# A change to a kernel

A Trainium2 kernel in raw Bass. Each change is traced through the code before it is run; then its result is given, and at the end why.

## The inputs

From the reference program:

~~~python
D_MODEL = 1024
BATCH = 1
SEQ = 1024
DEPTH = 1
DEC_BATCH = 1
DEC_SEQ = 64
PAST_LEN = 2048
CHUNK = 64
D_MIX = D_MODEL
POOL_WIDTH = D_MIX // 2
POOL_WINDOWS = (2, 4, 8, 16)
N_POOL_GROUPS = len(POOL_WINDOWS)
POOL_GROUP_W = POOL_WIDTH // N_POOL_GROUPS
POOL_HIST = max(POOL_WINDOWS) - 1
HEAD_DIM = 64
N_HEADS = (D_MIX - POOL_WIDTH) // HEAD_DIM
N_KV_HEADS = 2
GQ = N_HEADS // N_KV_HEADS
ATTN_WIDTH = N_HEADS * HEAD_DIM
KV_WIDTH = N_KV_HEADS * HEAD_DIM
IN_WIDTH = POOL_WIDTH + ATTN_WIDTH + 2 * KV_WIDTH
WINDOW = 128
PREV_CHUNKS = WINDOW // CHUNK
N_EXPERTS = 64
TOP_K = 6
N_EXPERT_GROUPS = 8
TOPK_GROUPS = 4
D_EXPERT = 256
D_SHARED = 256
ROUTED_SCALE = 2.5
EXPERT_BLOCK = 128
NORM_EPS = 1e-6
kernel_name = 'streaming_pool_swa_sink_moe'
_drawn_inputs = setup_inputs
def setup_inputs(seed: int = 0) -> dict:
    key = jax.random.key(seed)
    ks = jax.random.split(key, 24)
    def nrm(k, shape, scale):
        return jax.random.normal(k, shape, jnp.float32) * scale
    kv_rows = min(WINDOW, PAST_LEN)
    return {
        'x_prompt': nrm(ks[0], (BATCH, SEQ, D_MODEL), 1.0),
        'x_sample': nrm(ks[1], (DEC_BATCH, DEC_SEQ, D_MODEL), 1.0),
        'c_prompt': nrm(ks[2], (BATCH, D_MODEL), 1.0),
        'c_sample': nrm(ks[3], (DEC_BATCH, D_MODEL), 1.0),
        'state_pool': nrm(ks[4], (DEPTH, DEC_BATCH, POOL_HIST, POOL_WIDTH), 1.0),
        'cache_k': nrm(ks[5], (DEPTH, DEC_BATCH, kv_rows, N_KV_HEADS, HEAD_DIM), 1.0),
        'cache_v': nrm(ks[6], (DEPTH, DEC_BATCH, kv_rows, N_KV_HEADS, HEAD_DIM), 1.0),
        'w_ada': nrm(ks[7], (DEPTH, D_MODEL, 6 * D_MODEL), 0.5 * D_MODEL ** -0.5),
        'b_ada': nrm(ks[8], (DEPTH, 6 * D_MODEL), 0.02),
        'norm_gains': 1.0 + nrm(ks[9], (DEPTH, 4, D_MODEL), 0.05),
        'w_in': nrm(ks[10], (DEPTH, D_MODEL, IN_WIDTH), D_MODEL ** -0.5),
        'w_pool': nrm(ks[11], (DEPTH, N_POOL_GROUPS, POOL_GROUP_W, POOL_GROUP_W), POOL_GROUP_W ** -0.5),
        'pool_scale': 1.0 + nrm(ks[12], (DEPTH, POOL_WIDTH), 0.05),
        'attn_sinks': nrm(ks[13], (DEPTH, N_HEADS), 0.5),
        'w_out': nrm(ks[14], (DEPTH, D_MIX, D_MODEL), D_MIX ** -0.5),
        'w_router': nrm(ks[15], (DEPTH, D_MODEL, N_EXPERTS), D_MODEL ** -0.5),
        'router_bias': nrm(ks[16], (DEPTH, N_EXPERTS), 0.01),
        'w_gate': nrm(ks[17], (DEPTH, N_EXPERTS, D_MODEL, D_EXPERT), D_MODEL ** -0.5),
        'w_up': nrm(ks[18], (DEPTH, N_EXPERTS, D_MODEL, D_EXPERT), D_MODEL ** -0.5),
        'w_down': nrm(ks[19], (DEPTH, N_EXPERTS, D_EXPERT, D_MODEL), D_EXPERT ** -0.5),
        'ws_gate': nrm(ks[20], (DEPTH, D_MODEL, D_SHARED), D_MODEL ** -0.5),
        'ws_up': nrm(ks[21], (DEPTH, D_MODEL, D_SHARED), D_MODEL ** -0.5),
        'ws_down': nrm(ks[22], (DEPTH, D_SHARED, D_MODEL), D_SHARED ** -0.5),
    }
def setup_inputs(seed=0):
    import zlib
    import numpy as np
    out = dict(_drawn_inputs(seed))
    spreads = {}
    factors = {'attn_sinks': 8.0}
    for name, (base, spread) in spreads.items():
        noise = np.random.default_rng([zlib.crc32(name.encode()), seed]).standard_normal(out[name].shape)
        drawn = base * np.exp(spread * noise) if base else spread * noise
        out[name] = __import__('jax').numpy.asarray(drawn.astype(out[name].dtype))
    for name, factor in factors.items():
        out[name] = (out[name] * factor).astype(out[name].dtype)
    return out
~~~

## The kernel

This version passes the check below. Parts that the changes do not touch are left out, as marked.

~~~python
from contextlib import ExitStack
import concourse.bass as bass
from concourse import mybir
F32 = mybir.dt.float32
F32R = mybir.dt.float32r
BF16 = mybir.dt.bfloat16
I32 = mybir.dt.int32
U32 = mybir.dt.uint32
ALU = mybir.AluOpType
ACT = mybir.ActivationFunctionType
AX = mybir.AxisListType
P = 128
# ... lines 13 to 16 left out
NT = -(-N // P)
ROWS = [min(P, N - P * t) for t in range(NT)]
# ... lines 19 to 28 left out
NE, TOPK, EG, TOPG = 64, 6, 8, 4
# ... lines 30 to 54 left out
def build(nc, x_prompt, x_sample, c_prompt, c_sample, state_pool, cache_k, cache_v, w_ada, b_ada,
# ... lines 56 to 58 left out
    with ExitStack() as ctx:
# ... lines 60 to 98 left out
        ss2 = sb("ss2", [P, NT])
        r2 = sb("r2", [P, NT])
# ... lines 101 to 187 left out
        score = [g_buf(NE) for _ in range(2)]
# ... lines 189 to 206 left out
        cols = score[0][:, 0:8]
# ... lines 208 to 210 left out
        ps = ctx.enter_context(nc.psum_tensor("ps", [P, 8, 512], F32))
        def bank(b):
            return ps[:, b, :]
# ... lines 214 to 234 left out
        dchain = sem("dchain")
# ... lines 236 to 285 left out
        score_s = sem("score_s")
# ... lines 287 to 303 left out
        slots_s = sem("slots_s")
        tab_init = sem("tab_init")
        tab_st = sem("tab_st")
        route_mm = sem("route_mm")
# ... lines 308 to 311 left out
        dn_ready = sem("dn_ready")
        round_gu = sem("round_gu")
        lo_gu = sem("lo_gu")
        tabr_in = sem("tabr_in")
        idx_s = sem("idx_s")
        gathered = [sem("gathered_even"), sem("gathered_odd")]
        xt_mm = sem("xt_mm")
        xt_s = sem("xt_s")
        xtl_s = sem("xtl_s")
        gu_mm = sem("gu_mm")
        silu_s = sem("silu_s")
        act_s = sem("act_s")
        at_mm = sem("at_mm")
        at_s = sem("at_s")
        slot_col = sem("slot_col")
        dn_mm = sem("dn_mm")
        yw_s = sem("yw_s")
        added = sem("added")
        y_in = [sem(f"y_in{t}") for t in range(NT)]
        fin_ss = sem("fin_ss")
        fin_ms = sem("fin_ms")
        fin_sq = sem("fin_sq")
        fin_g = sem("fin_g")
        fin_s = [sem("fin_even"), sem("fin_odd")]
        def chained(eng, s):
            n = [0]
            def link(ins):
                n[0] += 1
                ins.then_inc(s, 1)
                eng.wait_ge(s, n[0])
            return link
        def rows_of(prompt, sample, t):
            return prompt[0, P * t:P * (t + 1), :] if t < SEQ // P else sample[0, :, :]
        ada_view = w_ada[0].rearrange("(k p) n -> p k n", p=P)
        gate_v = w_gate[0].rearrange("e (p k) n -> e p (k n)", k=KD)
        up_v = w_up[0].rearrange("e (p k) n -> e p (k n)", k=KD)
        down_v = w_down[0].rearrange("e (k p) n -> e p k n", p=P)
        groups = []
        for ct in range(NG):
            for a, n_ in THIRDS:
                groups.append(("ct", ct, a, n_))
        N_U = len(groups)
        for g in range(3):
            groups.append(("v", g, 0, 0))
        N_V = len(groups)
        for ct in range(NG, 9):
            for a, n_ in THIRDS:
                groups.append(("ct", ct, a, n_))
        N_PROJ = len(groups)
        for g in range(NG):
            for a, n_ in BLOCKS:
                groups.append(("pool", g, a, n_))
        VECS = [(2, 0, 1), (3, 2, None), (4, 1, 2), (5, 3, 3)]
        LAST_U = N_V + 10
        ROWS_AT = [6, N_U, N_V + 3, N_V + 9]
        def evac_group(eng, n, kind, c, a, n_):
            src = bank(n % 4)
            def copy(out, in_):
                return eng.activation(out, in_, ACT.Copy)
            if kind == "v":
                if c < 2:
                    return copy(vt[:, 4 * c:4 * c + 4, :], src.rearrange("p (t n) -> p t n", t=4))
                return copy(vt[0:DEC, 9, :], src[0:DEC, 0:KV])
            if kind == "pool":
                out, sc = hT[:, c, a:a + n_], colv[:, 96 + c:97 + c]
                return eng.activation(out, src[:, 0:n_], ACT.Copy, scale=sc)
            m = min(n_, SEQ - a)
            if c < NG:
                if m < n_:
                    copy(u[:, c, US + HIST:UL], src[:, m:n_])
                return copy(u[:, c, HIST + a:HIST + a + m], src[:, 0:m])
            if c < 8:
                return copy(q[:, a // CHUNK:(a + n_) // CHUNK, c - 4, :],
                            src[:, 0:n_].rearrange("p (c n) -> p c n", n=CHUNK))
            if m < n_:
                copy(kT[:, SEQ + WIN:KL], src[:, m:n_])
# ... lines 388 to 395 stand in the diff
            return raw[m][:, bass.ds(((e + 1) & (RING - 1)) * WSLOT, MAT)]
        def lo_of(e, m, n=1):
            return lor[:, bass.ds(((e + 1) & (RING - 1)) * WSLOT + m * MAT, n * MAT)]
        def hi_of(e, m, n=1):
            if m == 2:
                return hi_dn[:, bass.ds(((e + 1) & (HIS - 1)) * WSLOT, MAT)]
            return hi_gu[:, bass.ds(((e + 1) & (HIS - 1)) * WSLOT + m * MAT, n * MAT)]
        def split_rest(eng, e, m):
            return eng.tensor_tensor(lo_of(e, m), raw_of(e, m), hi_of(e, m).bitcast(F32), ALU.subtract)
        def raw_at(m, s):
            return raw[m][:, s * WSLOT:s * WSLOT + MAT]
        def sh_raw(m):
            return raw_at(m, 3)
        def sh_lo(m):
            return lor[:, 3 * WSLOT + m * MAT:3 * WSLOT + (m + 1) * MAT]
        def sh_hi(m):
            return hi_dn[:, 0:MAT] if m == 2 else hi_gu[:, m * MAT:(m + 1) * MAT]
        LAST_GROUPS = [(0, 1), (1, 3), (3, 6), (6, NT)]
        def tiles(eng, tile, last):
            with eng.Fori(0, NE // 2 - 1) as p:
                tile(p * 2 + 1, 1)
                tile(p * 2 + 2, 0)
            with eng.Fori(0, GROUPS) as g:
                with eng.If(g * GROUP + (NE - 1) <= last):
                    with eng.Fori(0, GROUP // 2) as p:
                        for odd in (1, 0):
                            i = g * GROUP + p * 2 + (NE - odd)
                            with eng.If(i <= last):
                                tile(i, odd)
        def last_tile(eng, last, step):
            for odd in range(2):
                with eng.If((last & 1) == odd):
                    step(last, odd)
        block = ctx.enter_context(nc.Block())
        @block.sync
        def _(sp):
            sp.dma_start(stg[0:48, :], b_ada[0].rearrange("(r n) -> r n", n=P)).then_inc(small_in, 16)
            sp.dma_start(stg[48:80, :], norm_gains[0].rearrange("g (r n) -> (g r) n", n=P)).then_inc(small_in, 16)
            sp.dma_start(stg[80:88, :], c_prompt[0].rearrange("(r n) -> r n", n=P)).then_inc(small_in, 16)
            sp.dma_start(stg[88:96, :], c_sample[0].rearrange("(r n) -> r n", n=P)).then_inc(small_in, 16)
            sp.dma_start(stg[96:100, :], pool_scale[0].rearrange("(r n) -> r n", n=P)).then_inc(small_in, 16)
            for b in range(4):
                sp.dma_start(ada[b], ada_view[:, :, 512 * b:512 * (b + 1)]).then_inc(ada_in[b], 16)
            for t in range(NT):
                sp.dma_start(xb[t][0:ROWS[t], :], rows_of(x_prompt, x_sample, t)).then_inc(x_in[t], 16)
            w_in_v = w_in[0].rearrange("(k p) n -> p k n", p=P)
            sp.dma_start(w1[:, :, 0:PW], w_in_v[:, :, 0:PW]).then_inc(w_in_s[0], 16)
            sp.dma_start(w1[:, :, INW - KV:INW], w_in_v[:, :, INW - KV:INW]).then_inc(w_in_s[1], 16)
            sp.dma_start(w1[:, :, PW:INW - KV], w_in_v[:, :, PW:INW - KV]).then_inc(w_in_s[2], 16)
            sp.wait_ge(ada_mm, 4)
            sp.dma_start(wpool, w_pool[0].rearrange("g c d -> c g d")).then_inc(wpool_s, 16)
            sp.dma_start(vt[:, 8, :], cache_v[0, 0].rearrange("s h d -> s (h d)")).then_inc(vodd_s, 16)
            sp.wait_ge(rstd_s, 3)
            for i, (v, kind, gain_row) in enumerate(VECS):
                if i >= 1:
                    sp.wait_ge(row_s, 2 * i)
                sp.dma_start(brow, b_ada[0:1, D * v:D * (v + 1)].to_broadcast([P, D])).then_inc(bg_in, 16)
                if gain_row is not None:
                    sp.dma_start(grow, norm_gains[0, gain_row:gain_row + 1, :].to_broadcast([P, D])).then_inc(bg_in, 16)
                for k in range(KD):
                    m = KD * i + k
                    if m >= PIECES:
                        sp.wait_ge(acc_s, 2 * (m - PIECES + 1))
                    sp.dma_start(piece[m % PIECES], ada_view[:, k, D * v:D * (v + 1)]).then_inc(piece_in[m % PIECES], 16)
            sp.wait_ge(ev_s, N_V)
            sp.dma_start(vodd[0:64, 0:8, :], vt[64:128, 0:8, :]).then_inc(vodd_s, 16)
            sp.dma_start(vodd[64:128, 0:7, :], vt[0:64, 1:8, :]).then_inc(vodd_s, 16)
            sp.dma_start(v_p[0, 0].rearrange("s h d -> s (h d)"), vt[:, 7, :]).then_inc(stored, 16)
            sp.dma_start(v_s[0, 0, DEC:WIN].rearrange("s h d -> s (h d)"), vt[0:DEC, 9, :]).then_inc(stored, 16)
            sp.wait_ge(proj_mm, N_PROJ)
            sp.dma_start(wo[:, 0:NG, :], w_out[0, 0:PW].rearrange("(k p) n -> p k n", p=P)).then_inc(w_out_s, 16)
            for h in range(2):
                src = w_out[0, PW + 256 * h:PW + 256 * (h + 1)].rearrange("(j d) n -> d j n", d=HD)
                sp.dma_start(wo[64 * h:64 * h + 64, NG:NG + NJ, :], src).then_inc(w_out_s, 16)
            def load_gate_up(g, s):
                for m, v in enumerate((gate_v, up_v)):
# ... lines 472 to 562 left out
        def _(pool):
# ... lines 564 to 608 left out
            for t in range(NT):
                r, c = slice(0, ROWS[t]), t // (SEQ // P)
                if t >= LAG:
                    pool.wait_ge(slots_s, t - LAG + 1)
# ... lines 613 to 625 left out
            for t in range(NT - LAG, NT):
                pool.wait_ge(slots_s, t + 1)
# ... lines 628 to 643 left out
            pool.wait_ge(slots_s, NT + 1)
# ... lines 645 to 674 left out
        def _(act):
# ... lines 676 to 691 left out
            def roots(g):
                act.wait_ge(ms_s, g + 2)
                act.activation(rstd[:, 3 * g:3 * g + 3], ss[:, 3 * g:3 * g + 3], ACT.Sqrt).then_inc(sq_s, 1)
# ... lines 695 to 700 left out
            act.wait_ge(sq_s, 1)
            squares(1)
            roots(1)
            act.wait_ge(sq_s, 2)
            squares(2)
            row_copy(3)
            roots(2)
            act.wait_ge(tab_init, 16)
            for t in ACT_TILES:
                act.wait_ge(ht_mm, t + 1)
                act.activation(hT[:, :, P * t:P * (t + 1)], xt_ps(t), ACT.Copy).then_inc(hta_s, 1)
            act.wait_ge(mods_s, 1)
            act.wait_ge(ht_s, NT - len(ACT_TILES))
            act.wait_ge(hta_s, len(ACT_TILES))
            for k in range(DVE_K, KD):
                for c, n in enumerate((slice(0, SEQ), slice(SEQ, N))):
                    ins = act.activation(hT[:, k, n], hT[:, k, n], ACT.Identity, scale=a1[:, k, c:c + 1], bias=mods[:, k, c:c + 1])
                ins.then_inc(hma_s, 1)
            for n, (kind, c, a, n_) in enumerate(groups):
                act.wait_ge(proj_mm, n + 1)
                evac_group(act, n, kind, c, a, n_).then_inc(ev_s, 1)
                if n == N_PROJ - 1:
                    act.wait_ge(outs_mm, 2)
                    act.wait_ge(row_s, 8)
                    act.activation(outst_p[:, 0, :], bank(4)[0:HIST, :], ACT.Copy)
                    act.activation(outst_p[:, 1, :], bank(5)[0:HIST, :], ACT.Copy)
                    act.activation(outst_k[:, 0, :], bank(6)[:, 0:KV], ACT.Copy)
                    act.activation(outst_k[0:DEC, 1, :], bank(6)[0:DEC, KV:2 * KV], ACT.Copy).then_inc(outs_ev, 1)
                    act.wait_ge(outs_ev, 1)
                    act.dma_start(pool_p[0, 0], outst_p[:, 0, :]).then_inc(outs_st, 16)
                    act.dma_start(pool_s[0, 0], outst_p[:, 1, :]).then_inc(outs_st, 16)
                    act.dma_start(k_p[0, 0].rearrange("s h d -> s (h d)"), outst_k[:, 0, :]).then_inc(outs_st, 16)
                    act.dma_start(k_s[0, 0, DEC:WIN].rearrange("s h d -> s (h d)"), outst_k[0:DEC, 1, :]).then_inc(outs_st, 16)
            def exps(n):
                b, nk = n % 3, CHUNKS[n][2]
                act.wait_ge(mx_s, n + 1)
                if n >= 3:
                    act.wait_ge(pt_mm, n - 2)
                act.activation(small[:, b, 3, :], small[:, b, 2, :], ACT.Exp)
                for j in range(NJ):
                    src = ps[:, 2 * (n % 2) + j // 2, 192 * (j % 2):192 * (j % 2) + nk]
                    ins = act.activation(probs[b][:, j, 0:nk], src, ACT.Exp, bias=small[:, b, 1, j:j + 1],
                                         scale=HD ** -0.5, accum_out=small[:, b, 4, j:j + 1])
                ins.then_inc(ex_s, 1)
            def copy_pta(n):
                act.wait_ge(pt_mm, n + 1)
                if n >= 2:
                    act.wait_ge(pv_mm, n - 1)
                nk = CHUNKS[n][2]
                if nk >= 128:
                    act.activation(pta[n % 2], bank(4).rearrange("p (j n) -> p j n", j=NJ), ACT.Copy).then_inc(pta_s, 1)
                else:
                    act.sem_inc(pta_s, 1)
            def copy_o(n):
                act.wait_ge(pv_mm, n + 1)
                qc = CHUNKS[n][0]
                act.activation(hT[:, NG:NG + NJ, qc:qc + CHUNK],
                               bank(6 + n % 2)[:, 0:NJ * CHUNK].rearrange("p (j n) -> p j n", j=NJ), ACT.Copy).then_inc(o_s, 1)
            for m in range(NCH + 3):
                if m < NCH:
                    exps(m)
                if 2 <= m <= NCH + 1:
                    copy_pta(m - 2)
                if m >= 3:
                    copy_o(m - 3)
            def h2t_copy(t):
                act.wait_ge(h2t_mm, t + 1)
                act.activation(hT[:, :, P * t:P * t + ROWS[t]],
                               pair(4).rearrange("p (k n) -> p k n", k=KD)[:, :, 0:ROWS[t]], ACT.Copy).then_inc(h2t_s, 1)
            def round_x(t):
                r = slice(0, ROWS[t])
                act.wait_ge(h2t_s, t + 1)
                if t >= 2:
                    act.wait_ge(shg_mm, t - 1)
                act.activation(Xh[t % 2][:, :, r], hT[:, :, P * t:P * t + ROWS[t]], ACT.Copy).then_inc(xh_s, 1)
            def sigmoid(t):
                r = slice(0, ROWS[t])
# ... lines 778 to 784 stand in the diff
                if t >= 1:
                    act.wait_ge(sha_s, t)
                act.activation(sgs[r, :], bank(2)[r, 0:DE], ACT.Silu).then_inc(shs_s, 1)
# ... lines 788 to 801 stand in the diff
                act.activation(junkf[r, :], pair(2 * (t % 2))[r, :], ACT.Square, accum_out=ss1[r, t:t + 1]).then_inc(ssm_s, 1)
                if t >= 1:
                    h2t_copy(t - 1)
                if 1 <= t < 4:
                    act.wait_ge(wsh_s, 48)
                    act.activation(sh_hi(t - 1), sh_raw(t - 1), ACT.Copy).then_inc(wsh_hi, 1)
                act.wait_ge(msm_s, t + 1)
                act.activation(r1[r, t:t + 1], ss1[r, t:t + 1], ACT.Sqrt).then_inc(sqm_s, 1)
                if t == NT - 1:
                    sh_silu(0)
                act.wait_ge(x1_s, t + 1)
                act.activation(junkf[r, :], xf(t)[r, :], ACT.Square, accum_out=ss2[r, t:t + 1]).then_inc(ssx_s, 1)
                act.wait_ge(msx_s, t + 1)
                act.activation(r2[r, t:t + 1], ss2[r, t:t + 1], ACT.Sqrt).then_inc(sqx_s, 1)
            def round_gate_up(e):
                act.wait_ge(gu_ready, e + 1)
                for m in range(2):
                    act.activation(hi_of(e, m), raw_of(e, m), ACT.Copy).then_inc(round_gu, 1)
            def sh_tail(t):
                r = slice(0, ROWS[t])
                act.wait_ge(shd_mm, t + 1)
                if t >= 2:
                    act.wait_ge(shy_st[t % 2], 16 * (t // 2))
                act.activation(shy[t % 2][r, :], pair(0)[r, :], ACT.Copy).then_inc(shy_s, 1)
            def sh_at_copy(t):
                r = slice(0, ROWS[t])
                act.wait_ge(sht_mm, t + 1)
                src = bank(3)[:, 0:DE].rearrange("p (k n) -> p k n", k=KF)[:, :, r]
                act.activation(actTs[:, :, r], src, ACT.Copy)
                act.activation(aTsh[:, :, r], src, ACT.Copy).then_inc(ath_s, 1)
            def xt_copy(i):
                act.wait_ge(xt_mm, i + 1)
                act.activation(xTh, pair(6).rearrange("p (k n) -> p k n", k=KD), ACT.Copy).then_inc(xt_s, 1)
            sh_at_copy(0)
            round_x(2)
            sigmoid(NT - 2)
            for t in range(1, NT):
                sh_silu(t)
                if t == NT - 1:
                    xt_copy(0)
                sh_tail(t - 1)
                if t == 1:
                    h2t_copy(NT - 1)
                if t == 2:
                    sigmoid(NT - 1)
                if t < NT - 1:
                    sh_at_copy(t)
                if t + 2 < NT:
                    round_x(t + 2)
                if t == NT - 2:
                    for b in range(3):
                        act.wait_ge(x1_st[b], 16 * 3)
                    act.wait_ge(h2a_s, NT)
                    round_gate_up(0)
            def round_next(i):
                f = act.value_load(ftab[0:1, bass.ds(i + 1, 1)], min_val=0, max_val=2)
                e = act.value_load(etab[0:1, bass.ds(i + 1, 1)], min_val=0, max_val=NE - 1)
                with act.If(f > 1):
                    round_gate_up(e + 1)
            def silu_of(i):
                act.wait_ge(gu_mm, i + 1)
                act.activation(sg, bank(4)[:, 0:DE], ACT.Silu).then_inc(silu_s, 1)
            def at_copy(i):
                act.wait_ge(at_mm, i + 1)
                act.activation(aT, bank(5)[:, 0:DE].rearrange("p (k n) -> p k n", k=KF), ACT.Copy).then_inc(at_s, 1)
            def y_of(i, b):
                act.wait_ge(slot_col, i + 1)
                act.wait_ge(dn_mm, i + 1)
                act.activation(yw[b], pair(2), ACT.Copy, scale=wcol[b][:, 0:1]).then_inc(yw_s, 1)
            act.wait_ge(tables, 1)
            sh_at_copy(NT - 1)
            round_gate_up(1)
            silu_of(0)
            xt_copy(1)
            sh_tail(NT - 1)
            round_next(0)
            at_copy(0)
# ... lines 879 to 889 left out
            for g, (t0, t1) in enumerate(LAST_GROUPS):
# ... lines 891 to 899 left out
                act.activation(r3[:, t0:t1], ss3[:, t0:t1], ACT.Sqrt).then_inc(fin_sq, 1)
        @block.vector
        def _(dve):
# ... lines 903 to 905 left out
            dve.memset(ss2[:, :], 1.0)
# ... lines 907 to 1006 left out
                v = small[:, b, :, :]
                dve.wait_ge(ex_s, n + 1)
                link(dve.tensor_tensor(v[:, 5, :], v[:, 3, :], v[:, 4, :], ALU.add))
                link(dve.reciprocal(v[:, 6, :], v[:, 5, :]))
                dve.tensor_tensor(probs[b][:, :, 0:nk], probs[b][:, :, 0:nk],
                                  v[:, 6, :].unsqueeze(2).to_broadcast([P, NJ, nk]), ALU.mult).then_inc(pr_s, 1)
            def copy_ptb(n):
                dve.wait_ge(pt_mm, n + 1)
                if n >= 2:
                    dve.wait_ge(pv_mm, n - 1)
                if CHUNKS[n][2] % 128:
                    dve.tensor_copy(ptb[n % 2], bank(5)[0:64, :].rearrange("p (j n) -> p j n", j=NJ)).then_inc(ptb_s, 1)
                else:
                    dve.sem_inc(ptb_s, 1)
            dve.wait_ge(misc_in, 16 * 6)
            for m in range(NCH + 2):
                if m < NCH:
                    maxima(m)
                if 1 <= m <= NCH:
                    normalise(m - 1)
                if 2 <= m <= NCH + 1:
                    copy_ptb(m - 2)
            def route_a(t):
                r, b = slice(0, ROWS[t]), t % 2
                dve.wait_ge(score_s, t + 1)
                link(dve.tensor_tensor(sel[r, :], score[b][r, :], rbias[r, :], ALU.add))
                for g in range(EG):
                    ins = dve.max(g8[r, g, :], sel[r, EG * g:EG * g + 8])
                link(ins)
                link(dve.tensor_tensor(gs[r, :], g8[r, :, 0], g8[r, :, 1], ALU.add))
                of_j = gs[r, :].unsqueeze(1).to_broadcast([ROWS[t], EG, EG])
                of_i = gs[r, :].unsqueeze(2).to_broadcast([ROWS[t], EG, EG])
                dve.tensor_tensor(above[r, :, :], of_j, of_i, ALU.is_gt)
                link(dve.tensor_tensor(equal[r, :, :], of_j, of_i, ALU.is_equal))
                link(dve.tensor_tensor(equal[r, :, :], equal[r, :, :], lower8[r, :, :], ALU.mult))
                link(dve.tensor_tensor(above[r, :, :], above[r, :, :], equal[r, :, :], ALU.add))
                link(dve.tensor_reduce(gm[r, :], above[r, :, :], AX.X, ALU.add))
                link(dve.tensor_scalar(gm[r, :], gm[r, :], TOPG - 0.5, -3.0e38, ALU.is_gt, ALU.mult))
                sel_g = sel[r, :].rearrange("p (g e) -> p g e", g=EG)
                link(dve.tensor_tensor(sel_g, sel_g, gm[r, :].unsqueeze(2).to_broadcast([ROWS[t], EG, 8]), ALU.add))
                link(dve.max(top8[r, :], sel[r, :]))
                link(dve.max_index(ix8[r, :], top8[r, :], sel[r, :]))
                link(dve.tensor_copy(ixf[b][r, :], ix8[r, :]))
                link(dve.tensor_tensor(hit[b][r, :, :], iotae[r, :].unsqueeze(1).to_broadcast([ROWS[t], TOPK, NE]),
                                       ixf[b][r, 0:TOPK].unsqueeze(2).to_broadcast([ROWS[t], TOPK, NE]), ALU.is_equal))
                link(dve.tensor_reduce(sel[r, :], hit[b][r, :, :].rearrange("p k e -> p e k"), AX.X, ALU.add))
                dve.tensor_copy(maskb[r, t, :], sel[r, :]).then_inc(maskb_s, 1)
                link(dve.tensor_tensor(prod[r, :, :], hit[b][r, :, :],
                                       score[b][r, :].unsqueeze(1).to_broadcast([ROWS[t], TOPK, NE]), ALU.mult))
                link(dve.tensor_reduce(w6[r, 0:TOPK], prod[r, :, :], AX.X, ALU.add))
                link(dve.tensor_reduce(den[r, 0:1], w6[r, 0:TOPK], AX.X, ALU.add))
                link(dve.reciprocal(den[r, 0:1], den[r, 0:1]))
                dve.tensor_scalar(pairs[r, t, :, 1], w6[r, 0:TOPK], SCALE_R, den[r, 0:1], ALU.mult, ALU.mult)\
                    .then_inc(route_s, 1)
            def route_b(t):
                r, b = slice(0, ROWS[t]), t % 2
                dve.wait_ge(route_mm, t + 1)
                rank = rank_at(t)[r, :]
                link(dve.tensor_tensor(prod[r, :, :], hit[b][r, :, :], rank.unsqueeze(1).to_broadcast([ROWS[t], TOPK, NE]), ALU.mult))
                link(dve.tensor_reduce(r6[r, 0:TOPK], prod[r, :, :], AX.X, ALU.add))
                dve.scalar_tensor_tensor(dest[r, t, :], ixf[b][r, 0:TOPK], float(CAP), r6[r, 0:TOPK], ALU.mult, ALU.add)\
                    .then_inc(slots_s, 1)
            def sh_x(t):
                r = slice(0, ROWS[t])
                dve.wait_ge(xh_s, t + 1)
                dve.tensor_tensor(Xl[t % 2][:, :, r], hT[:, :, P * t:P * t + ROWS[t]], Xh[t % 2][:, :, r].bitcast(F32),
                                  ALU.subtract).then_inc(xl_s, 1)
            def sh_acts(t):
                r = slice(0, ROWS[t])
                dve.wait_ge(shs_s, 2 * (t + 1))
                if t >= 1:
                    dve.wait_ge(sht_mm, t)
                dve.tensor_tensor(acts[r, :], sgs[r, :], ups[r, :], ALU.mult).then_inc(sha_s, 1)
            def sh_act_rest(t):
                r = slice(0, ROWS[t])
                dve.wait_ge(ath_s, t + 1)
                dve.tensor_tensor(aTsl[:, :, r], actTs[:, :, r], aTsh[:, :, r].bitcast(F32), ALU.subtract).then_inc(sht_s, 1)
# ... lines 1084 to 1101 stand in the diff
                    sh_acts(0)
                dve.wait_ge(ssx_s, t + 1)
                mean_eps(ss2[r, t:t + 1]).then_inc(msx_s, 1)
                dve.wait_ge(sqx_s, t + 1)
                link(dve.reciprocal(r2[r, t:t + 1], r2[r, t:t + 1]))
                dve.scalar_tensor_tensor(junkf[r, :], xf(t)[r, :], r2[r, t:t + 1], rowsb[r, 1, c, :],
                                         ALU.mult, ALU.mult).then_inc(h2a_s, 1)
                if 2 <= t < 5:
                    m = t - 2
                    dve.wait_ge(wsh_hi, m + 1)
                    dve.tensor_tensor(sh_lo(m), sh_raw(m), sh_hi(m).bitcast(F32), ALU.subtract).then_inc(wsh_lo, 1)
            def tables_a():
                dve.wait_ge(route_mm, NT + 1)
                dve.memset(ntl, 1.0)
                link(dve.tensor_copy(cnt, rank_at(NT)))
                for j in range(1, NT):
                    link(dve.scalar_tensor_tensor(ntl, cnt, float(P * j), ntl, ALU.is_gt, ALU.add))
                link(dve.tensor_tensor_scan(tend[:, :], ones[:, 0:NE], ntl, 0.0, ALU.mult, ALU.add))
                dve.tensor_scalar(lasti[:, :], tend[0:1, :], -1.0, None, ALU.add)
                link(dve.tensor_scalar(past, tend[:, :], pcol[:, 0:1], None, ALU.is_le))
                link(dve.tensor_tensor(pstart, past, tend[:, :], ALU.mult))
                ef, st, two, new = [cols[:, 3 + k:4 + k] for k in range(4)]
                link(dve.tensor_reduce(ef, past, AX.X, ALU.add))
                link(dve.tensor_reduce(st, pstart, AX.X, ALU.max))
                link(dve.tensor_scalar(two, ef, NE - 1.5, 1.0, ALU.is_lt, ALU.add))
                link(dve.tensor_tensor(new, pcol[:, 0:1], st, ALU.is_equal))
                link(dve.tensor_tensor(st, pcol[:, 0:1], st, ALU.subtract))
                link(dve.tensor_scalar(cols[:, 0:1], ef, float(NE - 1), None, ALU.min))
                link(dve.tensor_tensor(cols[:, 1:2], new, two, ALU.mult))
                link(dve.scalar_tensor_tensor(cols[:, 2:3], cols[:, 0:1], float(NT), st, ALU.mult, ALU.add))
                dve.tensor_scalar(blocks[:, 0:1], cols[:, 2:3], float(NE * NT - 1), None, ALU.min).then_inc(slots_s, 1)
            def tables_b():
                dve.wait_ge(route_mm, NT + 2)
                dve.tensor_copy(tabi[:, :], bank(5)[0:1, P:3 * P]).then_inc(tables, 1)
            def tables_c():
                dve.wait_ge(route_mm, NT + 3)
                link(dve.tensor_copy(itab, bank(4)[:, 0:P]))
                link(dve.tensor_copy(wtab, bank(4)[:, P:2 * P]))
                for b in range(2):
                    dve.tensor_copy(idxg[b][:, 0:1], itab[:, b:b + 1]).then_inc(idx_s, 1)
            def mat_rest(e, m):
                dve.wait_ge(round_gu, 2 * e + m + 1)
                split_rest(dve, e, m).then_inc(lo_gu, 1)
            sh_act_rest(0)
            route_b(NT - 3)
            for t in range(1, NT - 1):
                sh_acts(t)
                sh_x(t + 1)
                sh_act_rest(t)
                if t == 1:
                    route_a(NT - 2)
                if t == 2:
                    route_a(NT - 1)
                if t == 3:
                    route_b(NT - 2)
                    route_b(NT - 1)
                if t == 4:
                    tables_a()
                if t == 5:
                    tables_b()
                if t == 6:
                    tables_c()
            mat_rest(0, 0)
            mat_rest(0, 1)
            sh_acts(NT - 1)
            def act_of(i):
                dve.wait_ge(silu_s, i + 1)
                dve.tensor_tensor(act_m, sg, bank(4)[:, DE:2 * DE], ALU.mult).then_inc(act_s, 1)
            def gate_up_rest(e):
                for m in range(2):
                    mat_rest(e, m)
            def xt_rest(i):
                dve.wait_ge(xt_s, i + 1)
                dve.tensor_tensor(xTl, pair(6).rearrange("p (k n) -> p k n", k=KD), xTh.bitcast(F32), ALU.subtract)\
                    .then_inc(xtl_s, 1)
            def slot_columns(i, b):
# ... lines 1178 to 1220 left out
        def _(pe):
# ... lines 1222 to 1303 left out
                        pe.transpose(bank(4)[0:HIST, P * g:P * (g + 1)], u[:, g, US - HIST:US], ident[:, :])
                        ins = pe.transpose(bank(5)[0:HIST, P * g:P * (g + 1)], u[:, g, UL - HIST:UL], ident[:, :])
                    ins.then_inc(outs_mm, 1)
                if n == N_PROJ - 1:
                    pe.wait_ge(ev_s, N_PROJ)
                    pe.transpose(bank(6)[:, 0:KV], kT[:, SEQ - WIN:SEQ], ident[:, :])
                    pe.transpose(bank(6)[0:DEC, KV:2 * KV], kT[:, SEQ + WIN:KL], ident[:, :]).then_inc(outs_mm, 1)
            def scores(n):
                b, (qc, kc, nk, _, _) = n % 2, CHUNKS[n]
                if n >= 2:
                    pe.wait_ge(ex_s, n - 1)
                for c in range(2):
                    for h in range(2):
                        r = slice(64 * h, 64 * h + 64)
                        ins = pe.matmul(ps[:, 2 * b + h, 192 * c:192 * c + nk], q[r, qc // CHUNK, 2 * c:2 * c + 2, :],
                                        kT[r, kc:kc + nk], start=True, stop=True)
                ins.then_inc(sc_mm, 1)
            def prob_t(n):
                b, nk = n % 3, CHUNKS[n][2]
                pe.wait_ge(pr_s, n + 1)
                if n >= 1:
                    pe.wait_ge(pta_s, n)
                    pe.wait_ge(ptb_s, n)
                for j in range(NJ):
                    if nk >= 128:
                        ins = pe.transpose(bank(4)[:, P * j:P * (j + 1)], probs[b][:, j, 0:128], ident[:, :])
                    if nk % 128:
                        ins = pe.transpose(bank(5)[0:64, P * j:P * (j + 1)], probs[b][:, j, nk - 64:nk], ident[:, :])
                ins.then_inc(pt_mm, 1)
            def pv(n):
                b, (_, _, nk, where, tile) = n % 2, CHUNKS[n]
                v = vodd if where == "odd" else vt
                pe.wait_ge(pta_s, n + 1)
                pe.wait_ge(ptb_s, n + 1)
                if n >= 2:
                    pe.wait_ge(o_s, n - 1)
                if nk >= 128:
                    for h in range(2):
                        r = slice(64 * h, 64 * h + 64)
                        ins = pe.matmul(bank(6 + b)[r, 0:NJ * CHUNK], v[:, tile, r], pta[b][:, 2 * h:2 * h + 2, :],
                                        start=True, stop=(nk == 128))
                if nk % 128:
                    for h in range(2):
                        r = slice(64 * h, 64 * h + 64)
                        ins = pe.matmul(bank(6 + b)[r, 0:NJ * CHUNK], v[0:64, tile + 1, r], ptb[b][:, 2 * h:2 * h + 2, :],
                                        start=(nk == 64), stop=True)
                ins.then_inc(pv_mm, 1)
            pe.wait_ge(ev_s, len(groups))
            pe.wait_ge(outs_ev, 1)
            pe.wait_ge(vodd_s, 48)
            for m in range(NCH + 3):
                if m < NCH:
                    scores(m)
                if 2 <= m <= NCH + 1:
                    prob_t(m - 2)
                if m >= 3:
                    pv(m - 3)
            pe.wait_ge(o_s, NCH)
            pe.wait_ge(w_out_s, 48)
            def mix(t, between):
                if t >= 2:
                    pe.wait_ge(res_s, t - 1)
                for half in range(2):
                    if half == 1:
                        between()
                    for k in range(KD):
                        ins = pe.matmul(bank(2 * (t % 2) + half)[0:ROWS[t], :], hT[:, k, P * t:P * t + ROWS[t]],
                                        wo[:, k, 512 * half:512 * half + 512], start=(k == 0), stop=(k == KD - 1))
                ins.then_inc(mix_mm, 1)
            def h2_t(t):
                r = slice(0, ROWS[t])
                pe.wait_ge(h2_s, t + 1)
                if t >= 1:
                    pe.wait_ge(h2t_s, t)
                for k in range(KD):
                    ins = pe.transpose(pair(4)[:, P * k:P * k + ROWS[t]], h2p[t % 2][r, P * k:P * (k + 1)], ident[r, r])
# ... lines 1380 to 1395 stand in the diff
                for s in range(min(t + 1, NT)):
                    ins = pe.matmul(out, (triub if s == t else onesb)[:, :], maskb[:, s, :],
                                    start=(s == 0), stop=(s == min(t, NT - 1)))
                ins.then_inc(route_mm, 1)
            for t in range(NT):
                def between():
                    if t >= 2:
                        logits(t - 2)
                    if t >= 3:
                        rank(t - 3)
                mix(t, between)
                if t >= 1:
                    h2_t(t - 1)
            def passes(out, at_h, at_l, w_h, w_l, k, first, last):
                pe.matmul(out, at_h[:, k, :], w_h, start=first, stop=False)
                pe.matmul(out, at_h[:, k, :], w_l, start=False, stop=False)
                return pe.matmul(out, at_l[:, k, :], w_h, start=False, stop=last)
            def swiglu_in(b, xh, xl, wh, wl):
                gh, gl = [w.rearrange("p (m k n) -> p m k n", m=2, k=KD) for w in (wh, wl)]
                for k in range(KD):
                    ins = passes(bank(b), xh, xl, gh[:, :, k, :], gl[:, :, k, :], k, k == 0, k == KD - 1)
                return ins
            def swiglu_out(b, ah, al, wh, wl):
                for half in range(2):
                    c = slice(512 * half, 512 * half + 512)
                    dh, dl = [w.rearrange("p (k n) -> p k n", k=KF) for w in (wh, wl)]
                    for k in range(KF):
                        ins = passes(bank(b + half), ah, al, dh[:, k, c], dl[:, k, c], k, k == 0, k == KF - 1)
                return ins
            at_lo = 3 * WSLOT
            def sh_in(t):
                pe.wait_ge(xl_s, t + 1)
                if t >= 1:
                    pe.wait_ge(shs_s, 2 * t)
                swiglu_in(2, Xh[t % 2], Xl[t % 2], hi_gu[:, 0:2 * MAT], lor[:, at_lo:at_lo + 2 * MAT]).then_inc(shg_mm, 1)
            def sh_out(t):
                pe.wait_ge(sht_s, t + 1)
                if t >= 1:
                    pe.wait_ge(shy_s, t)
                swiglu_out(0, aTsh, aTsl, hi_dn[:, 0:MAT], lor[:, at_lo + 2 * MAT:at_lo + 3 * MAT]).then_inc(shd_mm, 1)
            def sh_t(t):
                r = slice(0, ROWS[t])
                pe.wait_ge(sha_s, t + 1)
                if t >= 1:
                    pe.wait_ge(shd_mm, t)
                for k in range(KF):
                    ins = pe.transpose(bank(3)[:, P * k:P * k + ROWS[t]], acts[r, P * k:P * (k + 1)], ident[r, r])
                ins.then_inc(sht_mm, 1)
            pe.wait_ge(wsh_lo, 3)
            pe.wait_ge(res_s, NT - 1)
            sh_in(0)
            logits(NT - 2)
            rank(NT - 3)
            pe.wait_ge(res_s, NT)
            for t in range(1, NT):
                sh_t(t - 1)
                sh_in(t)
                if t == 2:
                    logits(NT - 1)
                if t == 3:
                    rank(NT - 2)
                    rank(NT - 1)
                    rank(NT)
                if t == 5:
                    pe.wait_ge(slots_s, NT + 1)
                    for k in range(2):
                        ins = pe.transpose(bank(5)[0:1, P * (k + 1):P * (k + 2)], cols[:, k:k + 1], ident[:, :])
                    ins.then_inc(route_mm, 1)
                if t == 6:
                    pe.wait_ge(tabr_in, 16)
                    for c in range(2):
                        ins = pe.transpose(bank(4)[:, P * c:P * (c + 1)], tabr[:, :, c], ident[:, :])
                    ins.then_inc(route_mm, 1)
                if t < NT - 1:
                    sh_out(t - 1)
                if t == 1:
# ... lines 1472 to 1540 left out
~~~

## The check

Each version is built for the chip and then run in the instruction-level simulator with its race detector on. The run must end, and the outputs must be finite and agree with the reference within bounds. A version can fail by a data race, a semaphore race, a deadlock, NaN or inf, wrong values, a read of memory that it has not written, or a refusal by the build. The simulator fills memory that was never written with NaN and refuses most reads of bytes that still belong to an earlier tile.

## Change 1, to the kernel above

~~~diff
--- before.py
+++ after.py
@@ -388,8 +388,10 @@
             return copy(kT[:, a:a + m], src[:, 0:m])
         NCH = len(CHUNKS)
         ACT_TILES, DVE_K = (5, 7), 5
+        def logit_at(t):
+            return bank(6 + t % 2)[:, NE * (t // 2 % 4):NE * (t // 2 % 4 + 1)]
         def rank_at(t):
-            return bank(7)[:, NE * t:NE * (t + 1)] if t < 8 else bank(t - 4)[:, 0:NE]
+            return bank(6 + t % 2)[:, NE * (4 + t // 2):NE * (5 + t // 2)] if t < 8 else bank(t - 4)[:, 0:NE]
         def xt_ps(t):
             return pair(4 + 2 * (t % 2)).rearrange("p (k n) -> p k n", k=KD)
         def raw_of(e, m):
@@ -778,7 +780,7 @@
                 act.wait_ge(log_mm, t + 1)
                 if t >= 2:
                     act.wait_ge(route_s, t - 1)
-                act.activation(score[t % 2][r, :], bank(6)[r, NE * (t % 8):NE * (t % 8 + 1)], ACT.Sigmoid).then_inc(score_s, 1)
+                act.activation(score[t % 2][r, :], logit_at(t)[r, :], ACT.Sigmoid).then_inc(score_s, 1)
             def sh_silu(t):
                 r = slice(0, ROWS[t])
                 act.wait_ge(shg_mm, t + 1)
@@ -788,14 +790,14 @@
                 act.activation(ups[r, :], bank(2)[r, DE:2 * DE], ACT.Copy).then_inc(shs_s, 1)
             for t in range(NT):
                 r = slice(0, ROWS[t])
-                if t >= 2:
-                    sigmoid(t - 2)
-                    act.activation(r2[0:1, 0:1], ss2[0:1, 0:1], ACT.Sqrt)
                 if t == NT - 1:
                     round_x(0)
                     act.wait_ge(res_s, t)
                     act.wait_ge(h2a_s, t)
                     round_x(1)
+                if t >= 2:
+                    sigmoid(t - 2)
+                    act.activation(r2[0:1, 0:1], ss2[0:1, 0:1], ACT.Sqrt)
                 act.wait_ge(mix_mm, t + 1)
                 if t >= 1:
                     act.wait_ge(h2_s, t)
@@ -1084,18 +1086,17 @@
             dve.wait_ge(row_s, 8)
             for t in range(NT):
                 r, c = slice(0, ROWS[t]), t // (SEQ // P)
+                if t == NT - 1:
+                    sh_x(0)
+                    sh_x(1)
                 if t >= 2:
                     route_a(t - 2)
-                if t == NT - 1:
-                    sh_x(0)
                 dve.wait_ge(ssm_s, t + 1)
                 mean_eps(ss1[r, t:t + 1]).then_inc(msm_s, 1)
                 dve.wait_ge(sqm_s, t + 1)
                 link(dve.reciprocal(r1[r, t:t + 1], r1[r, t:t + 1]))
                 dve.scalar_tensor_tensor(tmpf[r, :], pair(2 * (t % 2))[r, :], r1[r, t:t + 1], rowsb[r, 0, c, :],
                                          ALU.mult, ALU.mult).then_inc(res_s, 1)
-                if t == NT - 1:
-                    sh_x(1)
                 if t >= 3:
                     route_b(t - 3)
                 if t == NT - 1:
@@ -1380,16 +1381,19 @@
                 ins.then_inc(h2t_mm, 1)
             def logits(t):
                 pe.wait_ge(h2t_s, t + 1)
-                if t >= 1:
-                    pe.wait_ge(score_s, t)
-                out = bank(6)[0:ROWS[t], NE * (t % 8):NE * (t % 8 + 1)]
+                if t >= 2:
+                    pe.wait_ge(score_s, t - 1)
+                if t >= 3:
+                    pe.wait_ge(slots_s, t - 2 if t < NT - 1 else NT - 1)
+                out = logit_at(t)[0:ROWS[t], :]
                 for k in range(KD):
                     ins = pe.matmul(out, hT[:, k, P * t:P * t + ROWS[t]], wrt[:, k, :], start=(k == 0), stop=(k == KD - 1))
                 ins.then_inc(log_mm, 1)
             def rank(t):
                 pe.wait_ge(maskb_s, min(t + 1, NT))
-                if 1 <= t < 8:
-                    pe.wait_ge(slots_s, t)
+                if 2 <= t < 8:
+                    pe.wait_ge(slots_s, t - 1)
+                    pe.wait_ge(score_s, t + 1)
                 elif t >= 8:
                     pe.wait_ge(h2t_s, NT)
                 out = rank_at(t)
~~~

### Trace

1. The hunks, in order.
 - Helpers: new `logit_at(t)`; `rank_at(t)` for t < 8 moves from bank 7 to bank `6 + t % 2`, columns from 256 up.
 - ACT `sigmoid`: reads `logit_at(t)` instead of bank 6.
 - ACT main loop: at t = NT-1, `round_x(0)` and `round_x(1)`, with their waits on `res_s` and `h2a_s`, go ahead of `sigmoid(t - 2)`.
 - DVE main loop: at t = NT-1, `sh_x(0)` and `sh_x(1)` go ahead of `route_a(t - 2)`.
 - PE `logits`: the `score_s` wait loosens from t to t-1, and a new `slots_s` wait appears.
 - PE `rank`: the `slots_s` wait loosens from t to t-1, and a `score_s` wait of t+1 is added.

2. Sizes. SEQ = 1024 gives 8 tiles of 128, and the 64 decode rows give a ninth, so NT = 9. `rows_of` agrees, as does `rank_at` with t = 8 and 9 in banks 4 and 5. The definition of N is left out, but `vt[0:DEC, 9, :]`, the prompt/sample split and `SEQ // P` fit only this.

3. New columns. `logit_at`: t = 0, 2, 4, 6 give bank 6 at 0, 64, 128, 192; t = 1, 3, 5, 7 give bank 7 likewise; t = 8 returns to bank 6 at 0. `rank_at`: t = 0 is bank 6 at 256, t = 7 is bank 7 at 448 to 512. All fit in a 512-column bank. Only t = 8 shares bytes with t = 0, whose read by `sigmoid(0)` is covered by `score_s` ≥ 7. A `start=True` matmul clears bits and not data in the bank, as the Trainium skill's PSUM page states. Each group here finishes on PE before the next begins, since matmuls complete in program order. The values survive.

4. Moved ACT block at t = 8. `round_x(0)` and `round_x(1)` need `h2t_s` ≥ 1 and ≥ 2, `res_s` ≥ 8 and `h2a_s` ≥ 8. DVE has raised the last two by the end of its iteration 7, before anything of iteration 8. Does the moved DVE block close a cycle? `sh_x(0)` and `sh_x(1)` wait for `xh_s` 1 and 2, which ACT now gives before `sigmoid(6)`. DVE then reaches `route_a(6)`, which waits for `score_s` ≥ 7. No cycle. Whether `Xh` or `Xl` share storage with the routing scratch is in lines left out.

5. PE order, from the loops: mix(2) carries logits(0); mix(3) carries logits(1), rank(0); mix(4) logits(2), rank(1); and so on to mix(8), logits(6), rank(5). Then come `sh_in(0)`, logits(7), rank(6). In the later loop, t = 2 runs logits(8), and t = 3 runs rank(7), rank(8), rank(9).

6. Waits of `rank(t)`. For t = 2: `slots_s` ≥ 1 is route_b(0), the last reader of bank 6; `score_s` ≥ 3 is sigmoid(2), which reads logits(2) in bank 6. Both producers precede it: logits(2) is in mix(4), rank(2) in mix(5). For t = 7: `slots_s` ≥ 6 is route_b(5), and `score_s` ≥ 8 is sigmoid(7). Rank(0) and rank(1) lose both waits. Is logits(0) still being read by `sigmoid(0)` when rank(0) writes bank 6? `maskb_s` ≥ 1 comes from route_a(0), which waits for `score_s` ≥ 1. That closes it, and rank(1) likewise.

7. Waits of `logits(t)` against the rank readers. `route_b(j)` raises `slots_s` to j+1, so `slots_s` ≥ t-2 covers route_b(t-3), which reads the other bank. The last rank before logits(t) in its own bank is rank(t-2), which wants `slots_s` ≥ t-1. Take t = 3: logits(3) writes bank 7 after `slots_s` ≥ 1, while route_b(1) reads rank(1) in bank 7.

8. Does another wait order them? Logits(3) needs `h2t_s` ≥ 4, from `h2t_copy(3)` in ACT iteration 4, which stands before that iteration's `sqm_s`. route_b(1) is in DVE iteration 4, after its wait for `sqm_s` ≥ 5. mix(5) needs only `res_s` ≥ 4, from iteration 3. Nothing printed puts route_b(1) before logits(3). Pool cannot either: h2_s 4 is demanded by ACT in iteration 4 before `ssm_s` 5, which route_b(1) itself needs. t = 2 is the same, with no `slots_s` wait at all against route_b(0). The columns are disjoint, but the skill's PSUM page counts a TensorE write against a VectorE read of one bank and quadrant as a collision whatever the columns. Whether they overlap in time depends on how long half 0 of mix(5) takes.

9. ACT against DVE in one bank. sigmoid(t) runs in ACT iteration t+2, after `msx_s` ≥ t+2 from DVE iteration t+1, where route_b(t-2) stands earlier. For sigmoid(2), `msx_s` ≥ 4 puts route_b(0) first. That pair is ordered.

10. The last arm: `t - 2 if t < NT - 1 else NT - 1`. For t = 8, logits(8) waits for `slots_s` ≥ 8. Who has incremented by then? The main DVE loop runs route_b(0) to route_b(5), making 6; `route_b(NT - 3)` is route_b(6), making 7. The eighth is `route_b(NT - 2)`, at t == 3 of the later DVE loop, and it opens with `dve.wait_ge(route_mm, t + 1)`, that is ≥ 8.

11. `route_mm` stands at 7 after rank(0) to rank(6). The eighth increment is rank(7), issued at `if t == 3:` in the PE loop, behind logits(8) at `if t == 2:` on the same PE stream. So PE waits for route_b(7), and route_b(7) waits for rank(7) behind that wait.

12. Could another increment fill it? `tables_a` also increments `slots_s`, but it waits for `route_mm` ≥ 10. Pool's `wait_ge(slots_s, NT + 1)` = 10 equals nine route_b plus that one, so no hidden producer is expected. ACT's `sigmoid(NT - 1)` waits for `log_mm` ≥ 9 and stalls too. The cycle is independent of timing.

13. Weighing. Two faults stand. The short `slots_s` wait leaves a PE write and a DVE read of one bank unordered from logits(2) on, an earlier place, but real overlap depends on the schedule. The wait for 8 at logits(8) cannot be met on any schedule. The forecast is a hang, with the bank conflict as the alternative if it is reported before the run reaches logits(8).

Verdict before the run: it deadlocks (chance of passing: 2 in 100).

### Result

The version failed with a data race.

~~~text
PsumBankConflict: PSUM bank conflict (core 0): DVE READ(ps) and the earlier PE WRITE(ps) both use PSUM bank 6, partitions 0-31, and nothing orders them: the earlier instruction is PE instruction #830 and engine DVE is only synchronized with PE instructions through #817.
Prior Instruction I-5022 :  PE Matmult out=[dt.float32@ps_set+3136:[[4096, 128], [1, 64]]] in=[dt.float32@wrt_set+256:[[512, 128], [1, 64]], dt.float32@arena_set+29184:[[50688, 128], [1, 128]]] start_tensor_calc=False stop_tensor_calc=False tile_size=(128, 128) tile_position=(0, 0) 
Current Instruction I-2721 : DVE TensorTensor wait:S[route_mm]>=1 out=[dt.float32@prod_set:[[384, 128], [1, 384]]] in=[dt.float32@arena_set+3200:[[50688, 128], [1, 384]], dt.float32@ps_set+3328:[[4096, 128], [0, 6], [1, 64]]] op=AluOpType.mult  update:S[dchain]++1
~~~

## Why change 1 failed

Another version passed the same check. Against the failing version:

~~~diff
--- before.py
+++ after.py
@@ -1383,8 +1383,7 @@
                 pe.wait_ge(h2t_s, t + 1)
                 if t >= 2:
                     pe.wait_ge(score_s, t - 1)
-                if t >= 3:
-                    pe.wait_ge(slots_s, t - 2 if t < NT - 1 else NT - 1)
+                    pe.wait_ge(slots_s, t - 1)
                 out = logit_at(t)[0:ROWS[t], :]
                 for k in range(KD):
                     ins = pe.matmul(out, hT[:, k, P * t:P * t + ROWS[t]], wrt[:, k, :], start=(k == 0), stop=(k == KD - 1))
~~~

The message names a pair of the same core. Offset 3136 is bank 6 (6 × 512 = 3072) plus 64, which is `logit_at(2)`. The DVE instruction waits for `route_mm` ≥ 1 and reads 3328, bank 6 plus 256: `rank_at(0)` in `route_b(0)`. The change put both in one bank, but the `slots_s` wait starts at `if t >= 3:`, so logits(2) waits only for `h2t_s` ≥ 3 and `score_s` ≥ 1. Neither shows that `route_b(0)` has read.

DVE's knowledge of PE likely ends at the last transpose of `h2_t(2)`: ACT's `h2t_copy(2)` precedes the `sqm_s` increment that DVE awaits. Eight matmuls of mix(4) half 0 and k = 0 to 4 of logits(2) then make 13, which is 830 − 817; `wrt_set+256` is k = 4.

The repair's `pe.wait_ge(slots_s, t - 1)`, under `if t >= 2:`, covers `route_b(t-2)`, the last reader of that bank. It is a real cure. In the kernel before the change, logits had bank 6 and ranks bank 7 (the ninth and tenth ranks apart).

The deciding rule comes from the Trainium skill's PSUM page: a TensorE write and a VectorE read in one bank and quadrant collide even at disjoint columns, with wrong data mostly read. On the chip the result of the read would be at risk whenever the two overlap in time.

The trace in hindsight. Step 8 reached the cause: "t = 2 is the same, with no `slots_s` wait at all against route_b(0)" is the reported pair. Step 13 went wrong. It ranked the cycle first because "real overlap depends on the schedule", assuming without a check that the checker needs the two accesses to coincide. The check runs with a race detector, and the message objects that "nothing orders them". Step 5's own list puts logits(2) in mix(4), well before logits(8) in the later PE loop, so the missing order is met first.

The second fault, the wait for `slots_s` ≥ 8 at logits(8) against rank(7) behind it, holds by the printed lines, but the run stopped before it (not run). The passing version does not have it: there the wait is 7, which `route_b(NT - 3)` meets after rank(6). The other counts of the trace hold when recounted. Two sentences are loose, without effect on the verdict. Step 6 says that rank(0) and rank(1) "lose both waits", but before the change rank(0) had neither and rank(1) had only `slots_s` ≥ 1. Step 9 places sigmoid(t) in ACT iteration t+2, but sigmoid(7) and sigmoid(8) run after the main loop.

To carry over. When a change puts two kinds of PSUM result in one bank, check for each PE write a wait that covers the last other-engine reader of that bank, from the first trip that shares it. Rank an unordered pair by where it stands in the program, not by whether the two would overlap in time.
